# A change to a kernel

A Trainium2 kernel in Tile. Each change is traced through the code before it is run; then its result is given, and at the end why.

## The inputs

From the reference program:

~~~python
D_MODEL = 1024
BATCH = 1
SEQ = 512
DEPTH = 1
N_MIXERS = 4
CHUNK = 64
CONV_K = 5
PLE_DIM = 256
GDN_QK_HEADS = 8
GDN_V_HEADS = 16
GDN_HEAD_DIM = 128
GDN_KEY_WIDTH = GDN_QK_HEADS * GDN_HEAD_DIM
GDN_VAL_WIDTH = GDN_V_HEADS * GDN_HEAD_DIM
GDN_CONV_CH = 2 * GDN_KEY_WIDTH + GDN_VAL_WIDTH
GDN_IN = GDN_CONV_CH + GDN_VAL_WIDTH + 4 * GDN_V_HEADS
M2_D_INNER = 2 * D_MODEL
M2_HEAD_DIM = 64
M2_HEADS = M2_D_INNER // M2_HEAD_DIM
M2_GROUPS = 4
M2_HEADS_PER_GROUP = M2_HEADS // M2_GROUPS
M2_STATE = 128
M2_CONV_CH = M2_D_INNER + 2 * M2_GROUPS * M2_STATE
M2_IN = M2_D_INNER + M2_CONV_CH + 2 * M2_HEADS
HG_EXPAND = 128
HG_HEADS = D_MODEL // HG_EXPAND
HG_WIDTH = HG_HEADS * HG_EXPAND
HG_IN = 5 * HG_WIDTH
GLA_HEADS = 4
GLA_KEY_WIDTH = D_MODEL // 2
GLA_VAL_WIDTH = D_MODEL
GLA_K = GLA_KEY_WIDTH // GLA_HEADS
GLA_V = GLA_VAL_WIDTH // GLA_HEADS
GLA_GATE_RANK = 16
GLA_GATE_TEMP = 16.0
GLA_IN = 2 * GLA_KEY_WIDTH + 2 * GLA_VAL_WIDTH + 2 * GLA_GATE_RANK
~~~

The reference program's inputs, by name, type and shape:

~~~text
x: float32 [1, 512, 1024]
p: float32 [1, 1, 512, 256]
gdn_w_in: float32 [1, 1024, 6208]
gdn_conv_w: float32 [1, 5, 4096]
gdn_a_log: float32 [1, 2, 16]
gdn_dt_bias: float32 [1, 2, 16]
gdn_norm_w: float32 [1, 128]
gdn_w_out: float32 [1, 2048, 1024]
m2_w_in: float32 [0, 1024, 5184]
m2_conv_w: float32 [0, 5, 3072]
m2_conv_b: float32 [0, 3072]
m2_a_log: float32 [0, 2, 32]
m2_dt_bias: float32 [0, 2, 32]
m2_d: float32 [0, 32]
m2_norm_w: float32 [0, 2048]
m2_w_out: float32 [0, 2048, 1024]
hg_w_in: float32 [0, 1024, 5120]
hg_lb_logits: float32 [1, 1024]
hg_norm_w: float32 [0, 128]
hg_w_out: float32 [0, 1024, 1024]
gla_w_in: float32 [0, 1024, 3104]
gla_w_gk: float32 [0, 2, 16, 512]
gla_b_gk: float32 [0, 2, 512]
gla_norm_w: float32 [0, 256]
gla_w_out: float32 [0, 1024, 1024]
ln_g: float32 [1, 2, 1024]
ln_b: float32 [1, 2, 1024]
moe_w_group: float32 [1, 1024, 4]
moe_b_group: float32 [1, 4]
moe_w_router: float32 [1, 1024, 32]
moe_b_router: float32 [1, 32]
moe_w_gate: float32 [1, 4, 8, 1024, 256]
moe_w_up: float32 [1, 4, 8, 1024, 256]
moe_w_down: float32 [1, 4, 8, 256, 1024]
pe_w_gate: float32 [1, 1024, 1024]
pe_w_proj: float32 [1, 256, 1024]
~~~

## The kernel

This version passes the check below. Parts that the changes do not touch are left out, as marked.

~~~python
from contextlib import ExitStack
import concourse.bass as bass
import concourse.tile as tile
from concourse import mybir
from concourse._compat import with_exitstack
F32 = mybir.dt.float32
F32R = mybir.dt.float32r
BF16 = mybir.dt.bfloat16
I32 = mybir.dt.int32
AF = mybir.ActivationFunctionType
OP = mybir.AluOpType
AX = mybir.AxisListType
PSUM = bass.MemoryType.PSUM
P = 128
S = 512
D = 1024
KT = 8
NC_ = 4
NH = 16
NP = 8
ALPHA = 2.0 ** 0.25
EPS = 1e-6
LN_EPS = 1e-5
NEG = -1.0e30
NZ = (6, 5, 5, 0)
OVQ = 3
RA = 8
RB = 4
WS = 3
KQ = 4
YB = 1
HSOLVE = 0
HBUILD = 0
HSTEP = 500
ORD = 2
GE = "V"
BKK = 2
BK = 6
BW = 3
BKQ = 2
BSOL = 1
@with_exitstack
def program(ctx: ExitStack, tc: tile.TileContext, a: dict, out: bass.AP, dbg=None):
    nc = tc.nc
    V, A, G, T = nc.vector, nc.scalar, nc.gpsimd, nc.tensor
    consts = ctx.enter_context(tc.tile_pool(name="consts", bufs=1, side="left"))
    psum = ctx.enter_context(tc.tile_pool(name="psum", bufs=2, space=PSUM))
    def PT(shape, tag):
        return psum.tile(shape, F32, name=tag, bufs=1 if tag in ("pmisc", "ps3") else 2)
    ENG = mybir.EngineType
    tl, tr = ExitStack(), ExitStack()
    cst = consts.tile([P, 6, P], F32, name="cst")
    nc.sync.dma_start(cst, a["cst"])
    ident, UI, US, LI, LS, ones = (cst[:, i, :] for i in range(6))
    c1 = tl.enter_context(tc.tile_pool(name="c1", bufs=1, side="left"))
    cvw = c1.tile([P, 32, 5], F32, name="cvw")
    nc.sync.dma_start(cvw, a["conv_w"])
    gdnv = c1.tile([P, 2, 32], F32, name="gdnv")
    nc.sync.dma_start(gdnv[:, 0], a["a_log"].to_broadcast([P, 32]))
    nc.sync.dma_start(gdnv[:, 1], a["dt_bias"].to_broadcast([P, 32]))
    nw = c1.tile([P, 1], F32, name="nw")
    nc.sync.dma_start(nw, a["norm_w"])
    negm = c1.tile([P, 2, P], F32, name="negm")
    V.tensor_scalar(negm[:, 0], LS, NEG, None, op0=OP.mult)
    V.tensor_scalar(negm[:, 1], US, NEG, None, op0=OP.mult)
    big = tl.enter_context(tc.tile_pool(name="big", bufs=1, side="left"))
    wp = tl.enter_context(tc.tile_pool(name="wp", bufs=4, side="left"))
    hd = tr.enter_context(tc.tile_pool(name="hd", bufs=4, side="right"))
    wk = tr.enter_context(tc.tile_pool(name="wk", bufs=2, side="right"))
    dramp = ctx.enter_context(tc.tile_pool(name="dramp", bufs=1, space=bass.MemoryType.DRAM))
    ab_pool = tl.enter_context(tc.tile_pool(name="ab_pool", bufs=2, side="left"))
    sol = tl.enter_context(tc.tile_pool(name="sol", bufs=1, side="left"))
    xr2 = [ab_pool.tile([P, 4, S], F32, name="E") for _ in range(2)]
    xh = big.tile([P, KT, S], F32R, name="xh")
    xl = big.tile([P, KT, S], F32R, name="xl")
    wab = wp.tile([P, KT, 64], F32, name="wr", bufs=2)
    nc.sync.dma_start(wab, a["w_ab"])
    pab = psum.tile([P, NC_, 64], F32, name="pmisc", bufs=1)
    for kt in range(KT):
# ... lines 80 to 86 left out
    sm = tr.enter_context(tc.tile_pool(name="sm", bufs=1, side="right"))
    def sq(n, shape=(P, NC_, 32)):
        return sm.tile(list(shape), F32, name=n)
# ... lines 90 to 93 left out
    V.tensor_scalar(beta, beta, 1.0, None, op0=OP.add)
    V.reciprocal(beta, beta)
    tmp4 = wk.tile([P, 4, NC_, 32], F32, name="zs")
    e1, u1, d1, m1 = (tmp4[:, i] for i in range(4))
    A.activation(e1, ax, AF.Abs)
    A.activation(e1, e1, AF.Exp, scale=-1.0)
    V.tensor_scalar(u1, e1, 1.0, None, op0=OP.add)
# ... lines 101 to 103 left out
    V.tensor_scalar(m1, d1, 0.0, None, op0=OP.is_equal)
# ... lines 105 to 109 left out
    V.tensor_scalar(ax, ax, 0.0, None, op0=OP.max)
# ... lines 111 to 118 left out
    pg = psum.tile([P, 3, NC_, 32], F32, name="pmisc", bufs=1)
# ... lines 120 to 128 left out
    ptg = psum.tile([32, NC_, P], F32, name="pmisc", bufs=1)
    for c in range(NC_):
        T.transpose(ptg[:, c], gc[:, c], ident)
    gcT = wk.tile([32, NC_, P], F32, name="zs")
    V.tensor_copy(gcT, ptg)
    gcd = dramp.tile([32, NC_, P], F32, name="gcd")
# ... lines 135 to 139 left out
    def diag(f):
        for d in range(2):
            for b in range(4):
                q = 2 * d + b // 2
                f(d, b % 2, slice(32 * b, 32 * b + 32), slice(32 * q, 32 * q + 32))
    gcj = sm.tile([P, 16, NC_, 2], F32, name="gcj")
    diag(lambda d, w, s, q: V.tensor_copy(gcj[q, :, :, w], gc[s, :, 16 * d:16 * d + 16].rearrange("p c h -> p h c")))
    negb = sm.tile([P, 1, 32], F32, name="negb")
# ... lines 148 to 156 left out
    COPY = dict(G=G.tensor_copy, V=V.tensor_copy, A=lambda o, i: A.activation(o, i, AF.Copy))
    mark = {}
    def after(ins, gate):
        if gate is not None:
            tc.add_manual_dep(ins.ins, gate.ins.name, mybir.DependencyInfo(
                mybir.DependencyClass.NoSync, mybir.DependencyReason.DATA), reason="order")
    def project(src, parts, gate=None):
        ps = psum.tile([P, S], F32, name="pin")
        nk_ = len(parts)
        for k0 in range(0, nk_, 4):
            wr = wp.tile([P, 4, P], F32, name="wr", bufs=2)
            nc.sync.dma_start(wr, src[:, k0:k0 + 4])
            wh = wp.tile([P, 4, P], F32R, name="wh", bufs=BW)
            A.activation(wh, wr, AF.Copy)
            wl = wp.tile([P, 4, P], F32R, name="wl", bufs=BW)
# ... lines 172 to 182 left out
    def inproj(m, gate=None):
        return project(a["w_in"][m], xparts, gate)
    def conv_silu(ps, m, dst):
        y = wk.tile([P, S], F32, name="cv")
        A.activation(y, ps, AF.Copy, scale=cvw[:, m, 2:3])
        for j, (lo, hi) in ((0, (2, 512)), (1, (1, 512)), (3, (0, 511)), (4, (0, 510))):
            V.scalar_tensor_tensor(y[:, lo:hi], ps[:, lo + j - 2:hi + j - 2], cvw[:, m, j:j + 1],
                                   y[:, lo:hi], op0=OP.mult, op1=OP.add)
        A.activation(dst, y, AF.Silu)
    kcm, qcm, ktm, nv, kk, kq = {}, {}, {}, {}, {}, {}
    def do_k(p, gate=None):
        ps = inproj(8 + p, gate)
        kcm[p] = hd.tile([P, S], F32, name="kcm", bufs=BK)
        conv_silu(ps, 8 + p, kcm[p])
        pt = psum.tile([P, NC_, P], F32, name="pmisc", bufs=1)
        for c in range(NC_):
            T.transpose(pt[:, c], kcm[p][:, c * P:(c + 1) * P], ident)
        ktm[p] = hd.tile([P, NC_, P], F32, name="ktm", bufs=BK)
        A.activation(ktm[p], pt, AF.Copy)
        scr = wk.tile([P, P], F32, name="scr")
        for c in range(NC_):
            A.activation(scr, ktm[p][:, c], AF.Square, accum_out=nk2[:, c, p:p + 1])
        pk = psum.tile([P, NC_, P], F32, name="pmisc", bufs=1)
# ... lines 206 to 208 left out
        kk[p] = hd.tile([P, NC_, P], F32, name="kk", bufs=BKK)
        A.activation(kk[p], pk, AF.Copy)
    def do_q(p, gate=None):
        ps = inproj(p, gate)
        qcm[p] = hd.tile([P, S], F32, name="qcm", bufs=BK)
        conv_silu(ps, p, qcm[p])
        pt = psum.tile([P, NC_, P], F32, name="pmisc", bufs=1)
        for c in range(NC_):
            T.transpose(pt[:, c], qcm[p][:, c * P:(c + 1) * P], ident)
        scr = wk.tile([P, P], F32, name="scr")
        for c in range(NC_):
            A.activation(scr, pt[:, c], AF.Square, accum_out=nq2[:, c, p:p + 1])
        pk = psum.tile([P, NC_, P], F32, name="pmisc", bufs=1)
# ... lines 222 to 224 left out
        kq[p] = hd.tile([P, NC_, P], F32, name="kq", bufs=BKQ)
        A.activation(kq[p], pk, AF.Copy)
    def do_v(h, gate=None):
        ps = inproj(16 + h, gate)
        vc = wk.tile([P, S], F32, name="vc", bufs=1)
        conv_silu(ps, 16 + h, vc)
        pt = psum.tile([P, NC_, P], F32, name="pmisc", bufs=1)
        for c in range(NC_):
            T.transpose(pt[:, c], vc[:, c * P:(c + 1) * P], ident)
        if h % 2 == 0:
            nv[h // 2] = hd.tile([P, NC_, 2, P], F32, name="nv", bufs=3)
        V.tensor_tensor(nv[h // 2][:, :, h % 2], pt,
                        nk[:, :, h // 2:h // 2 + 1].to_broadcast([P, NC_, P]), op=OP.mult)
    def norms(qt):
        ps = slice(2 * qt, 2 * qt + 2)
        V.tensor_scalar(nk2[:, :, ps], nk2[:, :, ps], EPS, None, op0=OP.add)
        V.reciprocal(rk2[:, :, ps], nk2[:, :, ps])
        A.activation(nk[:, :, ps], nk2[:, :, ps], AF.Sqrt)
        for d in range(2):
            for e in range(2):
                hs = slice(16 * d + 4 * qt + e, 16 * d + 4 * qt + 4, 2)
                V.tensor_mul(sc[:, :, hs], beta[:, :, hs], rk2[:, :, ps])
                V.tensor_mul(scd[:, :, hs], sc[:, :, hs], egr[:, :, hs])
    def pre(qt):
        Nc = sol.tile([P, 32, 32], F32, name="N")
        for q in range(4):
            u0, t0 = 16 * (q // 2) + 4 * qt, 64 * (q % 2)
            nc.sync.dma_start(Nc[32 * q:32 * q + 32].rearrange("p (h c w) i -> p h c (w i)", h=4, c=4),
                              gcd[u0:u0 + 4, :, t0:t0 + 64][None].to_broadcast([32, 4, NC_, 64]))
        G.tensor_tensor(Nc, Nc, gcj[:, 4 * qt:4 * qt + 4].rearrange("p h c w -> p (h c w)")[:, :, None]
                        .to_broadcast([P, 32, 32]), op=OP.subtract)
        G.tensor_tensor(Nc, Nc, negb.to_broadcast([P, 32, 32]), op=OP.add)
        A.activation(Nc, Nc, AF.Exp)
        return Nc
    def solve(qt, Nc):
        kkc = sol.tile([P, 2, NC_, 2, 32], F32, name="kkc")
        nsc = sol.tile([P, 4, NC_, 2], F32, name="nsc")
        def gather(d, w, s, q):
            for pl in range(2):
                COPY[GE[(2 * d + w + pl) % len(GE)]](kkc[q, pl, :, w], kk[2 * qt + pl][s, :, s])
            V.tensor_scalar(nsc[q, :, :, w], sc[s, :, 16 * d + 4 * qt:16 * d + 4 * qt + 4]
                            .rearrange("p c h -> p h c"), -1.0, None, op0=OP.mult)
# ... lines 267 to 273 left out
        X = sol.tile([P, 32, 32], F32, name="YT")
        tmp = sol.tile([P, 16 * 16], F32, name="tmp")
# ... lines 276 to 286 left out
    def lay(qt, X):
        Ec = sol.tile([P, 32, 32], F32, name="Ec")
        Tc = sol.tile([P, 32, 32], F32, name="N")
# ... lines 290 to 295 left out
        T32 = sol.tile([P, NC_, 4, 32], F32, name="T32")
        T64 = sol.tile([P, NC_, 4, 64], F32, name="T64")
        def back(d, w, s, q):
            b = s.start // 32
            src = Tc[q].rearrange("p (h c w) i -> p w c h i", h=4, c=4)[:, w]
            if b % 2 == d:
                V.tensor_copy(T32[s], src)
            if b // 2 == d:
                o = 32 * w
                V.tensor_copy(T64[s, :, :, o:o + 32], src)
                if w == d:
                    G.memset(T64[s, :, :, 32 - o:64 - o], 0.0)
        diag(back)
        return Ec, T32, T64
    def build(qt, hf, Ec, T32, T64):
        E = ab_pool.tile([P, 16, P], F32, name="E")
        AT = ab_pool.tile([P, 16, P], F32, name="AT")
        c0 = (2 * hf, 2 - 2 * hf)
        for d in range(2):
            u0 = 16 * d + 4 * qt
            for cc in range(2):
                c = c0[d] + cc
                dc = wk.tile([P, 4, P], F32, name="dc", bufs=3)
# ... lines 319 to 331 left out
        def back(d, w, s, q):
            src = Ec[q].rearrange("p (h c w) i -> p w c h i", h=4, c=4)[:, w, c0[d]:c0[d] + 2]
            A.activation(E[s, 8 * d:8 * d + 8, s].rearrange("p (c h) i -> p c h i", c=2), src, AF.Copy)
        diag(back)
        def blocks(d, b):
            f, s = (2 * b, 2 * b + 1) if d == 0 else (2 * b + 1, 2 * b)
            return slice(32 * f, 32 * f + 32), slice(32 * s, 32 * s + 32)
        pq = psum.tile([P, 16, 32], F32, name="ps1")
        Q = wk.tile([P, 16, 32], F32, name="Q")
# ... lines 341 to 351 left out
        pe = psum.tile([P, 16, 32], F32, name="ps2")
        pt = psum.tile([P, 16, 32], F32, name="ps1")
# ... lines 354 to 370 left out
        pq = psum.tile([P, 8, 64], F32, name="ps1")
        Q = wk.tile([P, 8, 64], F32, name="Q")
# ... lines 373 to 376 left out
        A.activation(Q, pq, AF.Copy, scale=-1.0)
        pe = psum.tile([P, 8, 64], F32, name="ps2")
# ... lines 379 to 386 left out
    def steps(qt, hf, E, AT):
        if hf == 0:
            for pl in range(2):
                oacc[2 * qt + pl] = hd.tile([P, NC_, 2, P], F32, name="oacc", bufs=2)
        for n in (2 * hf, 2 * hf + 1):
            last = n == NC_ - 1
            for pl in range(2):
                for d in range(2):
# ... lines 395 to 401 left out
                    if n:
                        p1 = psum.tile([P, 2, 2, P], F32, name="ps1")
                        T.matmul(p1[:, 0], kcm[p][:, cs], st[p, d], start=True, stop=True, skip_group_check=True)
                        T.matmul(p1[:, 1], qcm[p][:, cs], st[p, d], start=True, stop=True, skip_group_check=True)
                        r = wk.tile([P, 2, P], F32, name="r", bufs=3)
# ... lines 407 to 417 left out
                    p2 = psum.tile([P, 2, P], F32, name="ps2")
                    for e in range(2):
                        T.matmul(p2[:, e], E[:, us + e], r[:, e], start=True, stop=True, skip_group_check=True)
                    w = wk.tile([P, 2, P], F32, name="w", bufs=3)
                    wd = wk.tile([P, 2, P], F32, name="wd", bufs=3)
# ... lines 423 to 426 left out
                    if not last:
                        p4 = psum.tile([P, 2, P], F32, name="ps2")
                        T.matmul(p4, ktm[p][:, c], wd, start=True, stop=True)
                        s2 = wk.tile([P, 2, P], F32, name="st", bufs=6)
# ... lines 431 to 437 left out
                    p3 = psum.tile([P, 2, P], F32, name="ps3", bufs=1)
# ... lines 439 to 445 left out
    z_dram = [ozd.tile([P, S], F32, name=f"zd{h}") for h in range(NH)]
    oz_dram = [ozd.tile([P, S], F32, name=f"ozd{h}") for h in range(NH)]
    def finish(p, sink=None):
        oa = oacc[p]
        ms = wk.tile([P, NC_, 2], F32, name="ms")
        scr = wk.tile([P, P], F32, name="scr")
# ... lines 452 to 454 left out
        rq2 = wk.tile([P, NC_, 1], F32, name="rq2")
        V.tensor_scalar(rq2[:, :, 0], nq2[:, :, p], EPS, 1.0 * P, op0=OP.add, op1=OP.mult)
        V.reciprocal(rq2, rq2)
        f = wk.tile([P, NC_, 2], F32, name="ff")
        V.scalar_tensor_tensor(f, ms, 1.0 / P, rq2.to_broadcast([P, NC_, 2]), op0=OP.mult, op1=OP.mult)
        V.tensor_scalar(f, f, EPS, None, op0=OP.add)
        V.reciprocal(f, f)
        V.tensor_tensor(f, f, rq2.to_broadcast([P, NC_, 2]), op=OP.mult)
        A.activation(f, f, AF.Sqrt)
        G.tensor_tensor(oa, oa, f[:, :, :, None].to_broadcast([P, NC_, 2, P]), op=OP.mult)
        for e in range(2):
            h = 2 * p + e
            pt = psum.tile([P, NC_, P], F32, name="pmisc", bufs=1)
            for c in range(NC_):
                T.transpose(pt[:, c], oa[:, c, e], ident)
            zs = wk.tile([P, S], F32, name="zs")
# ... lines 471 to 478 left out
    def do_z(h, gate=None):
        ps = inproj(32 + h, gate)
        zs = wk.tile([P, S], F32, name="zs")
        A.activation(zs, ps, AF.Silu)
        nc.sync.dma_start(z_dram[h], zs)
    def products(qt, gate=None):
        for p in (2 * qt, 2 * qt + 1):
            do_k(p, gate)
            do_q(p, gate)
        norms(qt)
    def hp(f, off, *args):
        if not off:
            return f(*args)
        with tc.high_priority(off):
            return f(*args)
    xacc_d = dramp.tile([P, NC_, D], F32, name="xacc")
    zt = list(range(NH))
    def do_z4(qt):
        nonlocal zt
        for h in zt[:NZ[qt]]:
            do_z(h)
        zt = zt[NZ[qt]:]
    def prod(qt):
        N = pre(qt)
        products(qt)
        X[qt] = solve(qt, N)
    X = {}
# ... lines 506 to 519 left out
    for qt in range(4):
# ... lines 521 to 542 left out
        if qt == 3:
            oh8 = big.tile([P, KT, S], F32R, name="xh")
            ol8 = big.tile([P, KT, S], F32R, name="xl")
            ov = [(oh8[:, h], ol8[:, h]) for h in range(8)]
            for n in ("kcm", "qcm", "ktm"):
                ov.append(tuple(hd.tile([P, S], F32R, name=n, bufs=BK) for _ in range(2)))
            o2 = hd.tile([P, 2, S], F32R, name="nv", bufs=3)
            ov.append((o2[:, 0], o2[:, 1]))
            for h, (oh, ol) in enumerate(ov):
                o = wk.tile([P, S], F32, name="zs")
# ... lines 553 to 555 left out
            for m in range(8):
                ps = project(a["w_out"][m], ov)
                yc = wk.tile([P, S], F32, name="cv")
                A.activation(yc, ps, AF.Copy)
                pt = psum.tile([P, NC_, P], F32, name="pin")
                for c in range(NC_):
                    T.transpose(pt[:, c], yc[:, c * P:(c + 1) * P], ident)
                xm = wk.tile([P, NC_, P], F32, name="zs")
# ... lines 564 to 567 left out
    per = ctx.enter_context(tc.tile_pool(name="per", bufs=1, side="left", reuse_waits="tile"))
    e1 = ExitStack()
    p1 = e1.enter_context(tc.tile_pool(name="p1", bufs=1, side="left", reuse_waits="tile"))
    x1h = per.tile([P, NC_, D], F32R, name="x1h")
    x1l = per.tile([P, NC_, D], F32R, name="x1l")
    ROW = per.tile([P, 528], F32, name="ROW")
    nc.sync.dma_start(ROW, a["rows"].to_broadcast([P, 528]))
    DESC, Q1, IO256, IO512 = ROW[:, 0:8], ROW[:, 8:16], ROW[:, 16:272], ROW[:, 16:528]
    VAL = per.tile([P, 8, 3], F32, name="VAL")
    nc.sync.dma_start(VAL, a["val"])
    x1 = per.tile([P, NC_, D], F32, name="x1")
    last_in = [nc.sync.dma_start(x1, xacc_d)]
    oh4 = p1.tile([P, 4, S], F32R, name="oh4")
    ol4 = p1.tile([P, 4, S], F32R, name="ol4")
    woh = p1.tile([P, 4, D], F32R, name="woh")
    wol = p1.tile([P, 4, D], F32R, name="wol")
    for h in range(4):
        for n in range(2):
            ns = slice(512 * n, 512 * n + 512)
            wr = p1.tile([P, 512], F32, name="wor", bufs=2)
# ... lines 588 to 594 left out
    ringA = rA.enter_context(tc.tile_pool(name="ringA", bufs=RA, side="right", reuse_waits="tile"))
    rts = ExitStack()
    rt = rts.enter_context(tc.tile_pool(name="rt", bufs=1, side="right", reuse_waits="tile"))
    x1d = dramp.tile([S, D], F32, name="x1d")
    def layernorm(dst, src, gb, pool):
        bs = pool.tile([P, 2, 6], F32, name="bs", bufs=2)
        for j in range(2):
            V.bn_stats(bs[:, j], src[:, j * 512:(j + 1) * 512])
        mv = pool.tile([P, 2], F32, name="mv", bufs=2)
        V.bn_aggr(mv, bs)
        x, y, t = (pool.tile([P, 1], F32, name=n, bufs=2) for n in ("lx", "ly", "lt"))
        V.tensor_scalar(x, mv[:, 1:2], LN_EPS, None, op0=OP.add)
        V.tensor_scalar(t.bitcast(I32), x.bitcast(I32), 1, None, op0=OP.arith_shift_right)
# ... lines 608 to 615 left out
    rx = rxs.enter_context(tc.tile_pool(name="rx", bufs=1, side="right", reuse_waits="tile"))
    lng = rx.tile([P, 2, D], F32, name="lng")
    last_in.append(nc.sync.dma_start(lng, a["ln"][:, 0:2].to_broadcast([P, 2, D])))
    wr = rx.tile([P, KT, 36], F32, name="wr")
    nc.sync.dma_start(wr, a["w_rt"])
    br = rt.tile([P, 1, 36], F32, name="br")
    nc.sync.dma_start(br, a["b_rt"].to_broadcast([P, 1, 36]))
    plg = PT([P, NC_, 36], "ps2")
    for i, c in enumerate((1, 2, 0, 3)):
# ... lines 625 to 633 left out
        xT = rx.tile([P, KT, P], F32, name="xT", bufs=2)
# ... lines 635 to 640 left out
        for kt in range(KT):
# ... lines 642 to 651 left out
    def rtile(shape, name, dt=F32, pool=None):
        return (pool or rt).tile([P] + list(shape), dt, name=name)
    lg = rtile((NC_, 36), "lg")
    V.tensor_tensor(lg, plg, br.to_broadcast([P, NC_, 36]), op=OP.add)
# ... lines 656 to 658 left out
    def first_max(src, n, nm):
        mx = rtile((NC_, 1), "mx" + nm)
        V.tensor_reduce(mx[:, :, 0], src, axis=AX.X, op=OP.max)
        oh = rtile((NC_, n), "oh" + nm)
        V.tensor_tensor(oh, src, mx.to_broadcast([P, NC_, n]), op=OP.is_equal)
        V.tensor_tensor(oh, oh, DESC[:, None, 8 - n:8].to_broadcast([P, NC_, n]), op=OP.mult)
        km = rtile((NC_, 1), "km" + nm)
        V.tensor_reduce(km[:, :, 0], oh, axis=AX.X, op=OP.max)
        V.tensor_tensor(oh, oh, km.to_broadcast([P, NC_, n]), op=OP.is_equal)
        return mx, oh
# ... lines 669 to 672 left out
    V.tensor_reduce(el, et, axis=AX.X, op=OP.add)
    m1, oh1 = first_max(el, 8, "1")
    V.scalar_tensor_tensor(el, oh1, -3.0e38, el, op0=OP.mult, op1=OP.add)
    m2, oh2 = first_max(el, 8, "2")
    OH = rtile((2, NC_, 32), "OH")
# ... lines 678 to 697 left out
    V.tensor_scalar(ci, ci, 5, None, op0=OP.arith_shift_right)
# ... lines 699 to 703 left out
    def of_token(tab, nm, tmp):
        r = rtile((2, NC_), nm)
        V.tensor_tensor(tmp, OH, tab[:, None].to_broadcast([P, 2, NC_, 32]), op=OP.mult)
        V.tensor_reduce(r, tmp, axis=AX.X, op=OP.add)
        return r
# ... lines 709 to 731 left out
    V.scalar_tensor_tensor(sel, b_, 3.0, tpre, op0=OP.add, op1=OP.add)
    dsel = rtile((2, NC_), "dsel")
    V.tensor_sub(dsel, tg, sel)
    V.scalar_tensor_tensor(dsel, b_, 0.0, dsel, op0=OP.is_equal, op1=OP.mult)
    V.tensor_add(sel, sel, dsel)
    main = rtile((2, NC_), "main")
    V.tensor_scalar(main, sel, 8.0, None, op0=OP.is_lt)
    sl = rtile((2, NC_), "sl")
    V.scalar_tensor_tensor(sl, sel, 32.0, u_, op0=OP.mult, op1=OP.add)
    gid = rtile((2, NC_), "gid")
    V.scalar_tensor_tensor(gid, tq, 256.0, sl, op0=OP.mult, op1=OP.add)
    V.scalar_tensor_tensor(gid, gid, 1.0, main, op0=OP.add, op1=OP.mult)
    sq_ = per.tile([P, 8, 8], F32, name="sq_")
# ... lines 745 to 751 left out
    V.tensor_reduce(jr, jf, axis=AX.X, op=OP.add)
    jsel = per.tile([P, 8, 4], I32, name="jsel")
# ... lines 754 to 756 left out
    V.tensor_tensor(ge, gl, gm.to_broadcast([P, NC_, 4]), op=OP.subtract)
    e2 = rtile((NC_, 1), "e2")
# ... lines 759 to 764 left out
    V.scalar_tensor_tensor(den, e2, 1.0, gp, op0=OP.add, op1=OP.mult)
    V.reciprocal(cw[:, 0], den[:, :, 0])
    V.tensor_mul(cw[:, 1], cw[:, 0], e2[:, :, 0])
    def quad_weights():
        c8 = rtile((2, 8, 8), "c8")
        V.tensor_scalar(c8[:, 0], sq_, 0.0, None, op0=OP.is_ge)
        V.scalar_tensor_tensor(c8[:, 0], sq_, 256.0, c8[:, 0], op0=OP.is_lt, op1=OP.mult)
        V.tensor_tensor(c8[:, 1], c8[:, 0], cw.rearrange("p k c -> p (k c)")[:, None, :].to_broadcast([P, 8, 8]),
                        op=OP.mult)
        V.tensor_add(cq, c8[:, 1, :, 0:4], c8[:, 1, :, 4:8])
    cq = per.tile([P, 8, NC_], F32, name="cq")
    def table(hot, cols, nm):
# ... lines 777 to 784 left out
        gf = per.tile([P, 16], F32, name="gf" + nm)
        V.scalar_tensor_tensor(gf, pln[:, 1], 128.0, pln[:, 0], op0=OP.mult, op1=OP.add)
        gi = per.tile([P, 16], I32, name="gi" + nm)
# ... lines 788 to 790 left out
        V.scalar_tensor_tensor(gf, yf, 1.0e5, gf, op0=OP.mult, op1=OP.add)
# ... lines 792 to 795 left out
    def flat(t):
        return t.rearrange("p k c -> p (k c)")
    def table_main():
        sec = rtile((2, NC_), "sec")
        V.tensor_scalar(sec, sel, 4.0, None, op0=OP.is_ge)
        s128 = rtile((2, NC_), "s128")
        V.scalar_tensor_tensor(s128, sec, -128.0, sl, op0=OP.mult, op1=OP.add)
        col = rtile((2, NC_), "col")
        V.scalar_tensor_tensor(col, tq, 2.0, sec, op0=OP.mult, op1=OP.add)
        V.scalar_tensor_tensor(col, col, 1.0, main, op0=OP.add, op1=OP.mult)
        V.tensor_scalar(col, col, -1.0, None, op0=OP.add)
        hot = rtile((8, P), "hot", BF16)
        V.tensor_tensor(hot, IO256[:, None, 0:P].to_broadcast([P, 8, P]),
                        flat(s128)[:, :, None].to_broadcast([P, 8, P]), op=OP.is_equal)
        cols = rtile((8, 16), "cols")
        V.tensor_tensor(cols, IO32[:, None, 0:16].to_broadcast([P, 8, 16]),
                        flat(col)[:, :, None].to_broadcast([P, 8, 16]), op=OP.is_equal)
        return table(hot, cols, "m")
    NL = 16
    def table_over():
        lim = rtile((1, 32), "lim")
        V.tensor_scalar(lim, pre, -32.0, 160.0, op0=OP.mult, op1=OP.add)
        V.tensor_scalar(lim, lim, 32.0, None, op0=OP.max)
        nb = rtile((1, 32), "nb")
        V.tensor_sub(nb, cnt, lim)
        nbi = rtile((1, 32), "nbi", I32)
        V.tensor_scalar(nbi, nb, 0.0, 127.0, op0=OP.max, op1=OP.add)
        V.tensor_scalar(nbi, nbi, 7, None, op0=OP.arith_shift_right)
        V.tensor_copy(nb, nbi)
        cum = rtile((2, 1, 32), "cum")
        V.tensor_copy(cum[:, 0], nb)
        for j in range(5):
            s_, d_ = cum[:, j % 2], cum[:, 1 - j % 2]
            o = 1 << j
            V.tensor_copy(d_[:, :, :o], s_[:, :, :o])
            V.tensor_add(d_[:, :, o:], s_[:, :, o:], s_[:, :, :32 - o])
        inc = cum[:, 1]
        exc = rtile((1, 32), "exc")
        V.tensor_sub(exc, inc, nb)
        ntot = per.tile([P, 1], I32, name="ntot")
        V.tensor_copy(ntot, inc[:, 0, 31:32])
        le = ek.tile([P, NL, 32], BF16, name="h")
        V.tensor_tensor(le, IO32[:, :NL, None].to_broadcast([P, NL, 32]), exc.to_broadcast([P, NL, 32]), op=OP.is_ge)
        l2 = ek.tile([P, NL, 32], BF16, name="h")
        V.tensor_tensor(l2, IO32[:, :NL, None].to_broadcast([P, NL, 32]), inc.to_broadcast([P, NL, 32]), op=OP.is_lt)
        V.tensor_mul(le, le, l2)
        V.tensor_tensor(le, le, IO32[:, None, :].to_broadcast([P, NL, 32]), op=OP.mult)
        ef = rtile((NL,), "ef")
        V.tensor_reduce(ef, le, axis=AX.X, op=OP.add)
        ei = rtile((NL,), "ei", I32)
        V.tensor_copy(ei, ef)
        elist = per.tile([P, 2, NL], I32, name="elist")
        V.tensor_scalar(elist[:, 0], ei, 7, None, op0=OP.bitwise_and)
        V.tensor_scalar(elist[:, 1], ei, 3, None, op0=OP.arith_shift_right)
        tlim = of_token(lim.to_broadcast([P, NC_, 32]), "tlim", t32)
        texc = of_token(exc.to_broadcast([P, NC_, 32]), "texc", t32b)
        V.tensor_sub(tlim, rank, tlim)
        oi = rtile((2, 2, NC_), "oi", I32)
        V.tensor_copy(oi[:, 0], tlim)
        V.tensor_scalar(oi[:, 1], oi[:, 0], 127, None, op0=OP.bitwise_and)
        V.tensor_scalar(oi[:, 0], oi[:, 0], 7, None, op0=OP.arith_shift_right)
        of = rtile((2, 2, NC_), "of")
        V.tensor_copy(of, oi)
        V.tensor_add(texc, texc, of[:, 0])
        V.scalar_tensor_tensor(texc, main, -1000.0, texc, op0=OP.mult, op1=OP.add)
        hot = rtile((8, P), "hot", BF16)
        V.tensor_tensor(hot, IO256[:, None, 0:P].to_broadcast([P, 8, P]),
                        flat(of[:, 1])[:, :, None].to_broadcast([P, 8, P]), op=OP.is_equal)
        cols = rtile((8, 16), "cols")
        V.tensor_tensor(cols, IO32[:, None, 0:16].to_broadcast([P, 8, 16]),
                        flat(texc)[:, :, None].to_broadcast([P, 8, 16]), op=OP.is_equal)
        return ntot, elist, table(hot, cols, "o")
    pj_d = dramp.tile([P, NC_, D], F32, name="pjd")
    with tc.tile_pool(name="pjp", bufs=1, side="left", reuse_waits="tile") as pjp:
        pT = pjp.tile([P, 2, S], F32, name="pT")
        nc.sync.dma_start(pT, a["pT"])
        wpj = pjp.tile([P, 2, D], F32, name="wpj")
        nc.sync.dma_start(wpj, a["pe_p"])
        for c in range(NC_):
            pj = pjp.tile([P, D], F32, name="pj", bufs=2)
            for n in range(2):
                ps = PT([P, 512], "pin")
                for f in range(2):
                    T.matmul(ps, pT[:, f, c * P:(c + 1) * P], wpj[:, f, 512 * n:512 * n + 512],
# ... lines 880 to 882 left out
    z = x1
    t2 = ExitStack()
    ringB = t2.enter_context(tc.tile_pool(name="ringB", bufs=RB, side="left", reuse_waits="tile"))
    ek = t2.enter_context(tc.tile_pool(name="ek", bufs=2, side="left", reuse_waits="tile"))
    ROLE = (ENG.DVE, ENG.DVE, ENG.DVE, ENG.Activation)
    def one_hot(q):
        At = ek.tile([P, NC_, 256], F32R, name="At", bufs=1)
        for c in range(NC_):
            a0 = ek.tile([P, 256], F32, name="h")
            V.tensor_scalar(a0, IO256, sq_[:, q, c:c + 1], None, op0=OP.is_equal)
            V.scalar_tensor_tensor(At[:, c], IO256, sq_[:, q, 4 + c:5 + c], a0, op0=OP.is_equal, op1=OP.add)
        return At
    def select(At):
        xgT = ek.tile([P, KT, 256], F32, name="xgT")
        for k2 in range(4):
            pt = PT([P, 2, 256], "pmisc")
            for i in range(2):
                ks = slice((2 * k2 + i) * P, (2 * k2 + i + 1) * P)
                for c in range(NC_):
                    for n, x_ in enumerate((x1h, x1l)):
                        T.matmul(pt[:, i], x_[:, c, ks], At[:, c], start=(i == 0 and c == 0 and n == 0),
                                 stop=(c == NC_ - 1 and n == 1), skip_group_check=True)
            A.activation(xgT[:, 2 * k2:2 * k2 + 2], pt, AF.Copy)
        return xgT
    def fetch(q, xg):
        for t in range(2):
            nc.gpsimd.indirect_dma_start(out=xg[:, t], out_offset=None, in_=x1d[:, :],
                                         in_offset=bass.IndirectOffsetOnAxis(ap=gim[:, 2 * q + t:2 * q + t + 1], axis=0))
    def fetched(xg):
        xgT = ek.tile([P, KT, 256], F32, name="xgT")
        for k2 in range(4):
            pt = PT([P, 2, 256], "pmisc")
            for i in range(2):
                for t in range(2):
                    T.transpose(pt[:, i, t * P:(t + 1) * P], xg[:, t, (2 * k2 + i) * P:(2 * k2 + i + 1) * P], ident)
            A.activation(xgT[:, 2 * k2:2 * k2 + 2], pt, AF.Copy)
        return xgT
    def stage(w, js):
        ws = ek.tile([P, 4, 512], F32, name="ws", bufs=WS)
        for p in range(4):
            src = w[:, bass.ds(js[p], 1)]
            if ROLE[p] == ENG.DVE:
                V.tensor_copy(ws[:, p:p + 1], src)
            else:
                A.activation(ws[:, p:p + 1], src, AF.Copy)
        return ws
    def quad(ps, l, w, first, last):
        for j in range(4):
            T.matmul(ps[32 * j:32 * j + 32], l[:, 32 * j:32 * j + 32], w[:, j], start=first, stop=last,
                     skip_group_check=True)
    def quad_js(q):
        return [nc.values_load(jsel[0:1, q, p:p + 1], engines=[ROLE[p]], min_val=0, max_val=3) for p in range(4)]
    def act(pg):
        h = ek.tile([P, 256], F32, name="h")
        A.activation(h, pg[:, 0:256], AF.Silu)
        V.tensor_mul(h, h, pg[:, 256:512])
        return h
    def flip_h(h):
        pt = PT([P, 2, P], "pmisc")
        for f in range(2):
            T.transpose(pt[:, f], h[:, f * P:(f + 1) * P], ident)
        hT = ek.tile([P, 2, P], F32, name="hT", bufs=4)
        V.tensor_copy(hT, pt)
        return hT
    def load_gu(q, kt):
        w = ringA.tile([P, 4, 512], F32, name="w")
        i = nc.sync.dma_start(w, a["w_gu"][q, kt])
        if q == 0 and kt == 0:
            for j in last_in:
                after(i, j)
        return w
    def load_dn(q, n, f):
        w = ringB.tile([P, 4, 512], F32, name="w")
        nc.sync.dma_start(w, a["w_dn"][q, f, n])
        return w
    def up(q, xgT, js):
        pg = [PT([P, 512], "ps1" if q % 2 else "pin") for _ in range(2)]
        for kt in range(KT):
            quad(pg[0], xgT[:, kt, 0:P], gu[kt], kt == 0, kt == KT - 1)
            quad(pg[1], xgT[:, kt, P:2 * P], stage(gu[kt], js), kt == 0, kt == KT - 1)
            if q < 7:
                gu[kt] = load_gu(q + 1, kt)
        return pg
    def slots(q):
        oh = e2.tile([P, 2, 512], F32R, name="oh", bufs=1)
        for t in range(2):
            V.tensor_scalar(oh[:, t], IO512, gfm[:, 2 * q + t:2 * q + t + 1], None, op0=OP.is_equal)
        return oh
    def down(q, hT, js):
        ys = []
        for n in range(2):
            py = [PT([P, 512], "ps2") for _ in range(2)]
            for f in range(2):
                w = dn[n, f]
                quad(py[0], hT[0][:, f], w, f == 0, f == 1)
                quad(py[1], hT[1][:, f], stage(w, js), f == 0, f == 1)
                if q < 7:
                    dn[n, f] = load_dn(q + 1, n, f)
            y = (ek.tile([P, 2, 2, 512], F32R, name="xgT") if q > 5 and n else
                 e2.tile([P, 2, 2, 512], F32R, name="y", bufs=YB))
            for t in range(2):
                A.activation(y[:, t, 0], py[t], AF.Copy)
                V.tensor_tensor(y[:, t, 1], py[t], y[:, t, 0].bitcast(F32), op=OP.subtract)
            ys.append(y)
        return ys
    def combine(oh, y, c, tag):
        pc = PT([P, 512], tag)
        for t in range(2):
            for i in range(2):
                T.matmul(pc, oh[:, t, c * P:(c + 1) * P], y[:, t, i], start=(t + i == 0), stop=(t + i == 2))
        return pc
    def add(q, c, n, pc):
        ns = slice(512 * n, 512 * n + 512)
        V.scalar_tensor_tensor(z[:, c, ns], pc, cq[:, q, c:c + 1], z[:, c, ns], op0=OP.mult, op1=OP.add)
    def overflow():
        nv_ = nc.values_load(ntot[0:1, 0:1], min_val=0, max_val=NL)
        with tc.For_i(0, nv_, 1) as i:
            q = nc.values_load(elist[0:1, 0, bass.ds(i, 1)], min_val=0, max_val=7)
            j = nc.values_load(elist[0:1, 1, bass.ds(i, 1)], min_val=0, max_val=3)
            ii = per.tile([P, 1], I32, name="ii")
            V.tensor_copy(ii, gio[:, bass.ds(i, 1)])
            ff = per.tile([P, 2], F32, name="ff")
            V.tensor_copy(ff[:, 0:1], gfo[:, bass.ds(i, 1)])
            V.tensor_scalar(ff[:, 1:2], ff[:, 0:1], -512.0, None, op0=OP.add)
            xy = e2.tile([P, 2, D], F32, name="y", bufs=YB)
            xg, y = xy[:, 0], xy[:, 1]
            nc.gpsimd.indirect_dma_start(out=xg, out_offset=None, in_=x1d[:, :],
                                         in_offset=bass.IndirectOffsetOnAxis(ap=ii, axis=0))
            xt = ek.tile([P, 4, 512], F32, name="ws", bufs=WS)
            for n in range(2):
                pt = PT([P, 4, P], "pmisc")
                for k in range(4):
                    T.transpose(pt[:, k], xg[:, (4 * n + k) * P:(4 * n + k + 1) * P], ident)
                A.activation(xt[:, n].rearrange("p (k t) -> p k t", k=4), pt, AF.Copy)
            pg = PT([P, 512], "ps2")
            for k4 in range(2):
                w = ek.tile([P, 4, 512], F32, name="ws", bufs=WS)
                for k in range(4):
                    kt = 4 * k4 + k
                    nc.sync.dma_start(w[:, k:k + 1], a["w_gu"][bass.ds(q, 1), kt, :, bass.ds(j, 1)]
                                      .rearrange("o p j f -> (o p) j f"))
                    T.matmul(pg, xt[:, k4, k * P:(k + 1) * P], w[:, k], start=(kt == 0), stop=(kt == KT - 1))
            hT = flip_h(act(pg))
            w = ek.tile([P, 4, 512], F32, name="ws", bufs=WS)
            for n in range(2):
                py = PT([P, 512], "ps2")
                for f in range(2):
                    k = 2 * n + f
                    nc.sync.dma_start(w[:, k:k + 1], a["w_dn"][bass.ds(q, 1), f, n, :, bass.ds(j, 1)]
                                      .rearrange("o p j f -> (o p) j f"))
                    T.matmul(py, hT[:, f], w[:, k], start=(f == 0), stop=(f == 1))
                (A.copy if n else V.tensor_copy)(y[:, 512 * n:512 * n + 512], py)
            oh = e2.tile([P, 2, 512], F32, name="oh", bufs=1)
            for k in range(2):
                V.tensor_scalar(oh[:, k], IO512, ff[:, k:k + 1], None, op0=OP.is_equal)
            for c in range(NC_):
                for n in range(2):
                    ns = slice(512 * n, 512 * n + 512)
                    for k in range(2):
                        pc = PT([P, 512], "ps2")
                        T.matmul(pc, oh[:, k, c * P:(c + 1) * P], y[:, ns], start=True, stop=True)
                        V.scalar_tensor_tensor(z[:, c, ns], pc, cw[:, k, c:c + 1], z[:, c, ns], op0=OP.mult,
                                               op1=OP.add)
    NF = [(n, f) for n in range(2) for f in range(2)]
    gu = [load_gu(0, kt) for kt in range(KT)]
    dn = {nf: load_dn(0, *nf) for nf in NF}
    xgT = select(one_hot(0))
    gim, gfm = table_main()
    quad_weights()
    for q in range(6):
        js = quad_js(q)
        if q:
            oh = slots(q)
        pg = up(q, xgT, js)
        if q + 1 < KQ:
            xgT = select(one_hot(q + 1))
        else:
            if q + 1 == KQ:
                m1 = per.tile([P, NC_, D], F32, name="x1h")
                m2 = per.tile([P, NC_, D], F32, name="x1l")
                fetch(q + 1, m1[:, 0:2])
                fetch(q + 2, m1[:, 2:4])
                xp = 0
            xgT = fetched(m1[:, 2 * xp:2 * xp + 2])
            if q + 3 < 8:
                fetch(q + 3, m1[:, 2 * xp:2 * xp + 2])
            xp = 1 - xp
        if q == 0:
            ntot, elist, (gio, gfo) = table_over()
            rts.close()
            e2 = t2.enter_context(tc.tile_pool(name="e2", bufs=1, side="left", reuse_waits="tile"))
            oh = slots(0)
        hT = [flip_h(act(p)) for p in pg]
        for n, y in enumerate(down(q, hT, js)):
            for c in range(NC_):
                add(q, c, n, combine(oh, y, c, "ps1" if q % 2 else "pin"))
        if q == OVQ:
            overflow()
    js6, js7 = quad_js(6), quad_js(7)
    man = tc.manual_schedule(engines={ENG.PE, ENG.DVE, ENG.Activation, ENG.Pool, ENG.SP})
    man.__enter__()
    oh = slots(6)
    pg = up(6, xgT, js6)
    h = [act(p) for p in pg]
    xgT = fetched(m1[:, 2 * xp:2 * xp + 2])
    hT = [flip_h(x) for x in h]
    ys = down(6, hT, js6)
    lng2, wgr = m2[:, 0:2], [m2[:, 2], m2[:, 3]] + [m1[:, 2 * (1 - xp) + i] for i in range(2)]
    nc.sync.dma_start(lng2, a["ln"][:, 2:4].to_broadcast([P, 2, D]))
    for n, y in enumerate(ys):
        for c in range(NC_):
            add(6, c, n, combine(oh, y, c, "pin"))
    oh = slots(7)
    pg = up(7, xgT, js7)
    h = [act(p) for p in pg]
    hT = [flip_h(x) for x in h]
    wh_, wl_ = ([ringA.tile([P, 2, D], F32R, name="w") for _ in range(4)] for _ in range(2))
    wgh, wgl = ([w[:, i] for w in ws for i in range(2)] for ws in (wh_, wl_))
    def load_wg(kt):
        nc.sync.dma_start(wgr[kt % 4], a["pe_g"][kt])
    def split_wg(kt, e=None):
        A.activation(wgh[kt], wgr[kt % 4], AF.Copy)
        if e:
            e.tensor_tensor(wgl[kt], wgr[kt % 4], wgh[kt].bitcast(F32), op=OP.subtract)
    def split_v(kt):
        V.tensor_tensor(wgl[kt], wgr[kt % 4], wgh[kt].bitcast(F32), op=OP.subtract)
    def flip(c):
        r = []
        for n in range(2):
            pt = PT([P, 4, P], "ps3" if n else "pmisc")
            for k in range(4):
                T.transpose(pt[:, k], z[:, c, (4 * n + k) * P:(4 * n + k + 1) * P], ident)
            r.append(pt)
        return r
    def flip_split(c, r):
        for n in range(2):
            ks = slice(4 * n, 4 * n + 4)
            A.activation(xs[c % 2][:, 0, ks], r[n], AF.Copy)
            V.tensor_tensor(xs[c % 2][:, 1, ks], r[n], xs[c % 2][:, 0, ks].bitcast(F32), op=OP.subtract)
    def gate_mm(c, pg, n, kt):
        h, l = xs[c % 2][:, 0], xs[c % 2][:, 1]
        for m, (x_, w_) in enumerate(((h, wgh), (h, wgl), (l, wgh))):
            T.matmul(pg[n], x_[:, kt], w_[kt][:, 512 * n:512 * n + 512], start=(kt == 0 and m == 0),
                     stop=(kt == KT - 1 and m == 2))
    def gate_out(c, n, pg, e):
        ns = slice(512 * n, 512 * n + 512)
        sg = sgs[:, (2 * c + n) % 4]
        A.activation(sg, pg[n], AF.Sigmoid)
        e.tensor_tensor(sg, sg, pj[c // 2][:, c % 2, ns], op=OP.mult)
        e.tensor_tensor(z[:, c, ns], z[:, c, ns], sg, op=OP.add)
        nc.sync.dma_start(out[c * P:(c + 1) * P, ns], z[:, c, ns])
    for kt in range(4):
        load_wg(kt)
    ys = down(7, hT, js7)
    xs = [ringB.tile([P, 2, KT, P], F32R, name="w") for _ in range(2)]
    pj = [ringB.tile([P, 2, D], F32, name="w") for _ in range(2)]
    sgs = ek.tile([P, 4, 512], F32, name="ws", bufs=WS)
    pc = [combine(oh, ys[n], 0, "pin") for n in range(2)]
    split_wg(0, G)
    split_wg(1, G)
# ... lines 1143 to 1145 left out
    split_wg(3, G)
    layernorm(z[:, 0], z[:, 0], lng2, per)
    split_v(2)
    for kt in range(4, KT):
        load_wg(kt)
    for i in range(2):
        nc.sync.dma_start(pj[i], pj_d[:, 2 * i:2 * i + 2])
    pc = [combine(oh, ys[n], 1, "pin") for n in range(2)]
    r = flip(0)
    flip_split(0, r)
# ... lines 1156 to 1162 left out
        pg = [PT([P, 512], "ps2" if c % 2 else "ps1") for _ in range(2)]
        order = [(n, kt) for n in range(2) for kt in range(KT)] if c else [(n, kt) for kt in range(KT) for n in range(2)]
        for i, (n, kt) in enumerate(order):
# ... lines 1166 to 1222 left out
def kernel(**inputs):
# ... lines 1224 to 1228 left out
    aps = {k[3:]: nc.dram_tensor(k, v.shape, mybir.dt.from_np(v.dtype), kind="ExternalInput").ap()
           for k, v in arrays.items()}
    out = nc.dram_tensor("out_0", (S, D), F32, kind="ExternalOutput").ap()
# ... lines 1232 to 1236 left out
~~~

## The check

Each version is built for the chip and then run in the instruction-level simulator with its race detector on. The run must end, and the outputs must be finite and agree with the reference within bounds. A version can fail by a data race, a semaphore race, a deadlock, NaN or inf, wrong values, a read of memory that it has not written, or a refusal by the build. The simulator fills memory that was never written with NaN and refuses most reads of bytes that still belong to an earlier tile. Tile gives a tile its slot at its first write; tiles of one tag take their slots in the order in which the code first writes them, while other ready work may be reordered; a deadlock over slots is found when the kernel is built. The race detector takes semaphore waits and drains, with what follows from them, as order. Queue order serves between TensorE's matmuls and transposes, except in the row-tile case below; on another engine it does not order a compute instruction's write after an earlier compute instruction's read, whatever the distance. It also counts as data races, when nothing orders them, two engines on one PSUM bank and 32-partition quadrant, reads included; two matmuls from different row tiles of one tiling mode into one bank and quadrant; and two Pool instructions in which different Q7 cores both read or both write the same 16 partitions, the cores being counted from each operand's start partition. A wait on an engine's compute instruction covers its earlier compute instructions. Most reads of SBUF or PSUM bytes last written under another tensor's name are refused, padding included.

## Change 1, to the kernel above

~~~diff
--- before.py
+++ after.py
@@ -892,31 +892,30 @@
             V.tensor_scalar(a0, IO256, sq_[:, q, c:c + 1], None, op0=OP.is_equal)
             V.scalar_tensor_tensor(At[:, c], IO256, sq_[:, q, 4 + c:5 + c], a0, op0=OP.is_equal, op1=OP.add)
         return At
+    def gather(f):
+        xgT = ek.tile([P, KT, 256], F32, name="xgT")
+        def part(k2):
+            pt = PT([P, 2, 256], "ps3" if k2 % 2 else "pmisc")
+            for i in range(2):
+                f(pt[:, i], 2 * k2 + i, i == 0)
+            A.activation(xgT[:, 2 * k2:2 * k2 + 2], pt, AF.Copy)
+        return xgT, [lambda k2=k2: part(k2) for k2 in range(4)]
     def select(At):
-        xgT = ek.tile([P, KT, 256], F32, name="xgT")
-        for k2 in range(4):
-            pt = PT([P, 2, 256], "pmisc")
-            for i in range(2):
-                ks = slice((2 * k2 + i) * P, (2 * k2 + i + 1) * P)
-                for c in range(NC_):
-                    for n, x_ in enumerate((x1h, x1l)):
-                        T.matmul(pt[:, i], x_[:, c, ks], At[:, c], start=(i == 0 and c == 0 and n == 0),
-                                 stop=(c == NC_ - 1 and n == 1), skip_group_check=True)
-            A.activation(xgT[:, 2 * k2:2 * k2 + 2], pt, AF.Copy)
-        return xgT
+        def f(pt, k, first):
+            for c in range(NC_):
+                for n, x_ in enumerate((x1h, x1l)):
+                    T.matmul(pt, x_[:, c, k * P:(k + 1) * P], At[:, c], start=(first and c == 0 and n == 0),
+                             stop=(c == NC_ - 1 and n == 1), skip_group_check=True)
+        return gather(f)
     def fetch(q, xg):
         for t in range(2):
             nc.gpsimd.indirect_dma_start(out=xg[:, t], out_offset=None, in_=x1d[:, :],
                                          in_offset=bass.IndirectOffsetOnAxis(ap=gim[:, 2 * q + t:2 * q + t + 1], axis=0))
     def fetched(xg):
-        xgT = ek.tile([P, KT, 256], F32, name="xgT")
-        for k2 in range(4):
-            pt = PT([P, 2, 256], "pmisc")
-            for i in range(2):
-                for t in range(2):
-                    T.transpose(pt[:, i, t * P:(t + 1) * P], xg[:, t, (2 * k2 + i) * P:(2 * k2 + i + 1) * P], ident)
-            A.activation(xgT[:, 2 * k2:2 * k2 + 2], pt, AF.Copy)
-        return xgT
+        def f(pt, k, first):
+            for t in range(2):
+                T.transpose(pt[:, t * P:(t + 1) * P], xg[:, t, k * P:(k + 1) * P], ident)
+        return gather(f)
     def stage(w, js):
         ws = ek.tile([P, 4, 512], F32, name="ws", bufs=WS)
         for p in range(4):
@@ -942,7 +941,7 @@
         for f in range(2):
             T.transpose(pt[:, f], h[:, f * P:(f + 1) * P], ident)
         hT = ek.tile([P, 2, P], F32, name="hT", bufs=4)
-        V.tensor_copy(hT, pt)
+        A.activation(hT, pt, AF.Copy)
         return hT
     def load_gu(q, kt):
         w = ringA.tile([P, 4, 512], F32, name="w")
@@ -955,35 +954,46 @@
         w = ringB.tile([P, 4, 512], F32, name="w")
         nc.sync.dma_start(w, a["w_dn"][q, f, n])
         return w
-    def up(q, xgT, js):
+    def up(q, xgT, js, fill):
         pg = [PT([P, 512], "ps1" if q % 2 else "pin") for _ in range(2)]
+        ws = stage(gu[0], js)
         for kt in range(KT):
-            quad(pg[0], xgT[:, kt, 0:P], gu[kt], kt == 0, kt == KT - 1)
-            quad(pg[1], xgT[:, kt, P:2 * P], stage(gu[kt], js), kt == 0, kt == KT - 1)
+            w, s_ = gu[kt], ws
+            if kt < KT - 1:
+                ws = stage(gu[kt + 1], js)
+            quad(pg[0], xgT[:, kt, 0:P], w, kt == 0, kt == KT - 1)
+            quad(pg[1], xgT[:, kt, P:2 * P], s_, kt == 0, kt == KT - 1)
             if q < 7:
                 gu[kt] = load_gu(q + 1, kt)
+            if fill:
+                fill.pop(0)()
         return pg
     def slots(q):
         oh = e2.tile([P, 2, 512], F32R, name="oh", bufs=1)
         for t in range(2):
             V.tensor_scalar(oh[:, t], IO512, gfm[:, 2 * q + t:2 * q + t + 1], None, op0=OP.is_equal)
         return oh
-    def down(q, hT, js):
+    def down(q, hT, js, fill):
         ys = []
+        ws = stage(dn[0, 0], js)
         for n in range(2):
             py = [PT([P, 512], "ps2") for _ in range(2)]
             for f in range(2):
-                w = dn[n, f]
+                w, s_ = dn[n, f], ws
+                if n + f < 2:
+                    ws = stage(dn[NF[2 * n + f + 1]], js)
                 quad(py[0], hT[0][:, f], w, f == 0, f == 1)
-                quad(py[1], hT[1][:, f], stage(w, js), f == 0, f == 1)
+                quad(py[1], hT[1][:, f], s_, f == 0, f == 1)
                 if q < 7:
                     dn[n, f] = load_dn(q + 1, n, f)
-            y = (ek.tile([P, 2, 2, 512], F32R, name="xgT") if q > 5 and n else
-                 e2.tile([P, 2, 2, 512], F32R, name="y", bufs=YB))
+            y = (ek.tile([P, 2, 2, 512], F32R, name="xgT") if n else
+                 e2.tile([P, 2, 2, 512], F32R, name="y", bufs=1))
             for t in range(2):
                 A.activation(y[:, t, 0], py[t], AF.Copy)
                 V.tensor_tensor(y[:, t, 1], py[t], y[:, t, 0].bitcast(F32), op=OP.subtract)
             ys.append(y)
+            if fill:
+                fill.pop(0)()
         return ys
     def combine(oh, y, c, tag):
         pc = PT([P, 512], tag)
@@ -1046,56 +1056,57 @@
     NF = [(n, f) for n in range(2) for f in range(2)]
     gu = [load_gu(0, kt) for kt in range(KT)]
     dn = {nf: load_dn(0, *nf) for nf in NF}
-    xgT = select(one_hot(0))
+    xgT, parts = select(one_hot(0))
+    for f in parts:
+        f()
     gim, gfm = table_main()
     quad_weights()
-    for q in range(6):
-        js = quad_js(q)
-        if q:
-            oh = slots(q)
-        pg = up(q, xgT, js)
+    ntot, elist, (gio, gfo) = table_over()
+    rts.close()
+    e2 = t2.enter_context(tc.tile_pool(name="e2", bufs=1, side="left", reuse_waits="tile"))
+    jss = [quad_js(q) for q in range(8)]
+    xp, fill = 0, []
+    for q in range(8):
+        if q == 0 or q == OVQ + 1:
+            man = tc.manual_schedule(engines={ENG.PE, ENG.DVE, ENG.Activation, ENG.Pool, ENG.SP})
+            man.__enter__()
+        js = jss[q]
+        if q < 7 and q + 1 < KQ:
+            At = one_hot(q + 1)
+        pg = up(q, xgT, js, fill)
+        h = [act(p) for p in pg]
+        parts = []
         if q + 1 < KQ:
-            xgT = select(one_hot(q + 1))
-        else:
+            xgT, parts = select(At)
+        elif q < 7:
             if q + 1 == KQ:
                 m1 = per.tile([P, NC_, D], F32, name="x1h")
                 m2 = per.tile([P, NC_, D], F32, name="x1l")
                 fetch(q + 1, m1[:, 0:2])
                 fetch(q + 2, m1[:, 2:4])
-                xp = 0
-            xgT = fetched(m1[:, 2 * xp:2 * xp + 2])
+            xgT, parts = fetched(m1[:, 2 * xp:2 * xp + 2])
+        if parts:
+            parts.pop(0)()
+        hT = [flip_h(x) for x in h]
+        if parts:
+            parts.pop(0)()
+        oh = slots(q)
+        ys = down(q, hT, js, parts)
+        if KQ <= q + 1 < 8:
             if q + 3 < 8:
                 fetch(q + 3, m1[:, 2 * xp:2 * xp + 2])
             xp = 1 - xp
-        if q == 0:
-            ntot, elist, (gio, gfo) = table_over()
-            rts.close()
-            e2 = t2.enter_context(tc.tile_pool(name="e2", bufs=1, side="left", reuse_waits="tile"))
-            oh = slots(0)
-        hT = [flip_h(act(p)) for p in pg]
-        for n, y in enumerate(down(q, hT, js)):
-            for c in range(NC_):
-                add(q, c, n, combine(oh, y, c, "ps1" if q % 2 else "pin"))
+        fill = [lambda q=q, c=c, n=n, y=y, oh=oh: add(q, c, n, combine(oh, y, c, "ps1" if q % 2 else "pin"))
+                for n, y in enumerate(ys) for c in range(NC_)]
+        if q == 6:
+            lng2, wgr = m2[:, 0:2], [m2[:, 2], m2[:, 3]] + [m1[:, 2 * (1 - xp) + i] for i in range(2)]
+            nc.sync.dma_start(lng2, a["ln"][:, 2:4].to_broadcast([P, 2, D]))
         if q == OVQ:
+            for f in fill:
+                f()
+            fill = []
+            man.__exit__(None, None, None)
             overflow()
-    js6, js7 = quad_js(6), quad_js(7)
-    man = tc.manual_schedule(engines={ENG.PE, ENG.DVE, ENG.Activation, ENG.Pool, ENG.SP})
-    man.__enter__()
-    oh = slots(6)
-    pg = up(6, xgT, js6)
-    h = [act(p) for p in pg]
-    xgT = fetched(m1[:, 2 * xp:2 * xp + 2])
-    hT = [flip_h(x) for x in h]
-    ys = down(6, hT, js6)
-    lng2, wgr = m2[:, 0:2], [m2[:, 2], m2[:, 3]] + [m1[:, 2 * (1 - xp) + i] for i in range(2)]
-    nc.sync.dma_start(lng2, a["ln"][:, 2:4].to_broadcast([P, 2, D]))
-    for n, y in enumerate(ys):
-        for c in range(NC_):
-            add(6, c, n, combine(oh, y, c, "pin"))
-    oh = slots(7)
-    pg = up(7, xgT, js7)
-    h = [act(p) for p in pg]
-    hT = [flip_h(x) for x in h]
     wh_, wl_ = ([ringA.tile([P, 2, D], F32R, name="w") for _ in range(4)] for _ in range(2))
     wgh, wgl = ([w[:, i] for w in ws for i in range(2)] for ws in (wh_, wl_))
     def load_wg(kt):
@@ -1133,7 +1144,6 @@
         nc.sync.dma_start(out[c * P:(c + 1) * P, ns], z[:, c, ns])
     for kt in range(4):
         load_wg(kt)
-    ys = down(7, hT, js7)
     xs = [ringB.tile([P, 2, KT, P], F32R, name="w") for _ in range(2)]
     pj = [ringB.tile([P, 2, D], F32, name="w") for _ in range(2)]
     sgs = ek.tile([P, 4, 512], F32, name="ws", bufs=WS)
~~~

### Trace

1. The diff, hunk by hunk.
   - `gather(f)` replaces the bodies of `select` and `fetched`. It returns an `xgT` tile (ek, 2 bufs) and four closures. PSUM tags alternate `pmisc`, `ps3`, one buffer each.
   - `flip_h`: the PSUM copy moves from DVE to ScalarE.
   - `up`: staging runs one ahead (`ws`, 3 bufs), and one `fill` closure runs per kt.
   - `down`: staging runs one ahead, the n=1 `y` is always an ek `xgT` tile, and one closure runs per n.
   - Main part: `table_over`, `rts.close()` and pool `e2` come before the loop. All 32 `values_load` come first. One loop covers q=0..7, with manual scheduling for q=0..3 and from q=4 on. `combine`/`add` of q run inside `up(q+1)`.
   - The separate q=6, q=7 code and the later `down(7)` go.

2. `gather` closures. `lambda k2=k2: part(k2)` binds k2, and `part` uses the parameter `f` of its own call, so `for f in parts` in `program` does not disturb it. k=2*k2+i runs 0,1 | 2,3 | 4,5 | 6,7. `select` starts with `first and c == 0 and n == 0`: one clearing matmul per bank, with the second half (i=1) overwriting on cleared bits. That matches the Trainium skill's rule for groups sharing a bank on disjoint columns. `fetched` receives `pt[:, i]` of [P,256] and writes columns 0:128 and 128:256. Indices agree with the removed code.

3. PSUM size. `PT` gives `ps3` and `pmisc` one buffer each, and `pin`, `ps1`, `ps2` two: 8 banks. [P,2,256] F32 is 2048 bytes, one bank. No overrun.

4. Could `xgT`, with 2 slots and now three users per q, lock up? q=0: xgT(0) is in slot a. After `up(0)`, part 0 first writes xgT(1), slot b. In `down(0)`, y(0,1) needs a slot; xgT(0)'s last readers are the quads of `up(0)`, already issued, so it takes a. `up(1)` reads xgT(1) and runs 8 fills, which finish y(0,1). Then xgT(2) finds a slot, and y(1,1) takes the other. At q=6, xgT(7) and y(6,1) follow the pattern. At q=7 no gather is made, and y(7,1) finds both slots free after `up(7)`'s quads and fills. Eight closures meet eight kt trips, so none remains.

5. The e2 `y` and `oh` tags, one buffer each. y(q,0) and oh(q) are last read by fills in `up(q+1)`. `slots(q+1)` and `down(q+1)` come after it. Before `overflow()` at q=3, `for f in fill: f()` drains all eight, so its `xy` and `oh` find both slots free. The q=7 fill list is never run, but the tail calls `combine(oh, ys[n], 0, "pin")` with q=7's `oh` and `ys`, as before.

6. PSUM tags under interleaving. `up(q+1)` holds both buffers of one tag through all kt; combine(q) uses `"ps1" if q % 2 else "pin"`. q=0: pg(1) is ps1, combine(0) is pin. q=1: pg(2) is pin, combine(1) is ps1. The tags never match. pg(q) shares combine(q)'s tag but is released by `act`, issued in trip q. q=6: combine pin, pg(7) ps1. `start` in a combine clears bits in its own bank only, so an open quad accumulation is untouched.

7. `pmisc` and `ps3`: part 0 (pmisc), two `flip_h` (pmisc), part 1 (ps3), in `down` part 2 (pmisc) and part 3 (ps3). Each is evacuated by an ACT copy traced right after its PE writes. With engines in code order, no copy waits on a later instruction.

8. The `h` tag, 2 slots. `act` is called twice before either `flip_h`, filling both. Does anything between ask for a third? No: part 0 takes none. `one_hot(q+1)` runs before `up(q)`, after the earlier pair was read. `le` and `l2` are first written before the loop. `At` (one buffer): At(q)'s last matmuls are in `down(q-1)`, ahead of `one_hot(q+1)`.

9. Staging ahead. `up` kt=0: `ws` holds stage(gu[0]), then `s_` takes it and ws=stage(gu[1]). kt=6 stages gu[7]; kt=7 stages nothing. gu[kt] is replaced only after its quads, and gu[kt+1] is still q's own weight. At most 2 of 3 slots are live. `down`: at (0,0) NF[1], at (0,1) NF[2]=(1,0), at (1,0) NF[3]; (1,1) has n+f=2 and stages nothing. Each `s_` matches its `w`. Overflow uses three `ws` tiles when no staged one is live.

10. m1, m2 and `xp`. x1h and x1l are last read by select for 3, whose parts run in `down(2)`; `m1` under name x1h is first written by `fetch` at q=3. q=3: halves 0 and 1 get 4 and 5, half 0 is transposed, all four parts are done in `down(3)`, then `fetch(6, half 0)`, xp=1. q=4: half 1 read, fetch 7 into it, xp=0. q=5: half 0 read, no fetch, xp=1. q=6: half 1 read.

11. At q=6 `xp = 1 - xp` now runs before `wgr` is formed. The condition `KQ <= 7 < 8` holds, so xp becomes 0 and `2 * (1 - xp)` selects half 1, where the old code chose half 0. Does `load_wg` destroy q=7's rows? The transposes of half 1 are all traced by the end of `down(6)`, and `load_wg(2)` and `load_wg(3)` come after `down(7)`. Tile orders a tracked write after reads, so only consumed data is overwritten. The half differs but is dead.

12. `table_over` early. Its inputs (`pre`, `cnt`, `rank`, `main`, `t32`, `OH`) are built before the loop, and `rts.close()` still follows both tables and `quad_weights`. Of what outlives rt, gim, gfm, ntot, elist come from or feed `per` tiles; `cw`'s allocation is left out, but it was already read in `overflow` after the close. The body of `table` is partly left out. The set of pools open together has no new member, and no tile grew: y [P,2,2,512] is 8192 bytes, equal to xgT's 8*256*4.

13. `flip_h` on ACT: PSUM source, fp32 SBUF destination, legal for ScalarE. hT has 4 buffers and 2 are live.

14. Registers. `jss` holds 24 values on DVE and 8 on ACT; js4..js7 live across the dynamic loop. The old code held few at a time. The Trainium skill does not say how many registers an engine has, and no printed line bounds it. Values are loaded from `jsel` after it is written, and nothing rewrites it. This is a build risk without a line that makes it fail.

15. Manual schedule regions: entered at q=0, left at q=3 before `For_i`, entered again at q=4; the final exit lies in left-out lines, as before. Since each engine then follows code order and every slot request found its predecessor's last use earlier in code, no cycle forms. The Pool `fetch` calls in the regions follow the reads they overwrite.

16. Order of sums: fills run n outer, c inner, with q bound as a default; the z updates for q=3 precede overflow and those of q finish before q+1's. `cq` columns use the bound q, and `gfm` columns the q passed to `slots`. Results should match.

17. Weighing: the riskiest new access is y(q,1) in an `xgT` slot beside a half-built xgT(q+1). It is closed by `fill.pop(0)()` running eight times in `up(q+1)` before the next `gather` writes. The flipped m1 half is closed by `down(6, ...)` consuming all parts. What remains is register pressure and re-entry of the manual schedule. The forecast is a pass.

Verdict before the run: it passes the check (chance of passing: 77 in 100).

### Result

The version passed the check.

## Why change 1 passed

A near version deadlocked:

~~~text
DeadlockException: Deadlock detected!
Tile w_9675 (needed by I-9676, InstDMACopy from kernel.py::948) is waiting for a slot of tag 'w' (without tag= or offset=, a tile's tag is its name) of pool 'ringA' (bufs=8); all of that tag's slots are held by w_9197, w_9218, w_9239, w_9260, w_9281, w_9302, w_9323, w_9339.
Tile y_9545 (needed by I-9500, BassTileLoopBlock from kernel.py::1009) is waiting for a slot of tag 'y' (without tag= or offset=, a tile's tag is its name) of pool 'e2' (bufs=1); all of that tag's slots are held by y_9430.
If the tiles on a line above must be live at the same time, raise bufs= for their tag or give some of them another tag.
[cut]
~~~

From that version to this one:

~~~diff
--- before.py
+++ after.py
@@ -1103,4 +1103,7 @@
             nc.sync.dma_start(lng2, a["ln"][:, 2:4].to_broadcast([P, 2, D]))
         if q == OVQ:
+            for f in fill:
+                f()
+            fill = []
             man.__exit__(None, None, None)
             overflow()
~~~

The place most likely to break is the dynamic loop after q=3. `ys = down(q, hT, js, parts)` writes the n=0 tile as `e2.tile([P, 2, 2, 512], F32R, name="y", bufs=1)`, and the change defers its readers, the `combine` calls, to closures in `fill`. `overflow()` then asks for the same one-slot tag inside `tc.For_i`: `xy = e2.tile([P, 2, D], F32, name="y", bufs=YB)`.

In the near version nothing ran those closures before `overflow()`. They would have run in `up(4)`, after the loop. The message shows the circle's core: `y_9545`, needed by the `BassTileLoopBlock`, waits for tag `y` of pool `e2`, held by `y_9430`. The held `y_9430` is likely q=3's. The `ringA` wait on `w_9675` is likely downstream: eight weights cannot be released while the quads of the next `up` stand behind the loop.

`for f in fill: f()` and `fill = []` put all eight closures, four of which read the tile of tag `y`, before the loop, so the slot can be released. The rule, from the message and the slot behaviour: a one-slot tile's last reader must not stand behind a block, such as this loop, that writes the next tile of that tag. The old kernel ran each `add` straight after `down`, which protected it. For the other q up to 6 the deferred reads run in `up(q+1)`, before `down(q+1)` writes the next `y`; q=7's list is never run, and the tail calls `combine` itself.

On a chip. No chip run of this version is shown, and a pass in the simulator leaves that open.

The trace in hindsight. The forecast was right. Step 5 decided it: it names the drain, the one-slot `y` and `oh` tags and `overflow()`. Step 4 is loose where it says "now three users per q": each q up to 6 writes two tiles of tag `xgT`, the gathered `xgT(q+1)` and `y(q,1)`, and q=7 writes one; the walk that follows uses the right pair. Step 9 miscounts `overflow()`: an iteration writes four `ws` tiles in three slots (`xt`, one `w` for each of the two `k4`, and the `w` for `w_dn`), which is harmless because the first `w` has its last reader before the fourth tile is written. Step 10 is inexact where it places the parts in `down(2)` and `down(3)`: the first two run before `down`, by `parts.pop(0)()`, and only the last two inside it; the order of reads and overwrites that it concludes still holds. The pass settles the doubts of steps 14 and 15 for this build: 24 DVE and 8 ACT values are accepted, and the manual schedule can be left and entered again. Step 12 rested partly on the left-out `table` body and on the unprinted allocation of `cw`; step 15's final exit is also left out.

To carry over. When the readers of a one-slot tile are deferred into closures, check that every closure runs before any later block, above all a dynamic loop, asks for a tile of the same tag.
